# A change to a kernel

A Trainium2 kernel in Tile. Each change is traced through the code before it is run; then its result is given, and at the end why.

## The inputs

From the reference program:

~~~python
D_MODEL = 1024
BATCH = 1
SEQ = 1024
DEPTH = 1
CHUNK = 64
Q_BLOCK = 128
HEAD_DIM_A = 64
N_HEADS_A = D_MODEL // (2 * HEAD_DIM_A)
ATTN_WIDTH = N_HEADS_A * 2 * HEAD_DIM_A
ROPE_THETA = 10000.0
POOL_WINDOWS = (2, 4, 8, 16)
POOL_GROUPS = len(POOL_WINDOWS)
POOL_WIDTH = D_MODEL // 2
POOL_GROUP_DIM = POOL_WIDTH // POOL_GROUPS
N_BRANCHES = 2
IN_WIDTH = 3 * ATTN_WIDTH + POOL_WIDTH + N_BRANCHES * D_MODEL
SPLIT_POINTS = (ATTN_WIDTH, 2 * ATTN_WIDTH, 3 * ATTN_WIDTH, 3 * ATTN_WIDTH + POOL_WIDTH)
N_GROUPS = 4
EXPERTS_PER_GROUP = 8
N_EXPERTS = N_GROUPS * EXPERTS_PER_GROUP
TOP_K = 2
EXPERT_FF = D_MODEL // 2
MOE_BLOCK = 256
LN_EPS = 1e-5
RMS_EPS = 1e-5
ALPHA = (2.0 * DEPTH) ** 0.25
BETA = (8.0 * DEPTH) ** -0.25
NEG_INF = -1e30
kernel_name = 'hybrid_diffattn_pool_hmoe_deepnorm'
_first_inputs = setup_inputs
_narrow_inputs = setup_inputs
~~~

The reference program's inputs, by name, type and shape:

~~~text
x: float32 [1, 1024, 1024]
positions: int32 [1, 1024]
w_in: float32 [1, 1024, 5632]
gate_bias: float32 [1, 2048]
lam_vecs: float32 [1, 4, 64]
subln_gain: float32 [1, 128]
w_pool: float32 [1, 4, 128, 128]
pool_scale: float32 [1, 512]
w_branch_a: float32 [1, 1024, 1024]
w_branch_b: float32 [1, 512, 1024]
w_out: float32 [1, 1024, 1024]
ln1_gain: float32 [1, 1024]
ln1_bias: float32 [1, 1024]
w_router_group: float32 [1, 1024, 4]
b_router_group: float32 [1, 4]
w_router_expert: float32 [1, 1024, 32]
b_router_expert: float32 [1, 32]
w_gate_up: float32 [1, 32, 1024, 1024]
w_down: float32 [1, 32, 512, 1024]
ln2_gain: float32 [1, 1024]
ln2_bias: float32 [1, 1024]
~~~

## The kernel

This version passes the check below. Parts that the changes do not touch are left out, as marked.

~~~python
import math
from collections import deque
from contextlib import ExitStack
from functools import partial
import numpy as np
import concourse.bass as bass
import concourse.tile as tile
from concourse import mybir
F32 = mybir.dt.float32
F32R = mybir.dt.float32r
BF = mybir.dt.bfloat16
I32 = mybir.dt.int32
AF = mybir.ActivationFunctionType
OP = mybir.AluOpType
AX = mybir.AxisListType
IO = bass.IndirectOffsetOnAxis
DRAM = bass.MemoryType.DRAM
PSUM = bass.MemoryType.PSUM
T = 1024
D = 1024
NH = 8
NE = 32
CAP = 96
NBLK = -(-T // CAP)
ROWS = NBLK * CAP
MAXB = 2 * T // CAP
ALPHA = 2.0 ** 0.25
LAMBDA_INIT = 0.8 - 0.6 * math.exp(-0.3 * 0)
EPS = 1e-5
MAGIC = 1.5 * 2.0 ** 23
NEG = -1e30
BIG = 1e30
RS_BITS, RS_C, RS_K = float(0x5F1FFFF9), 2.38924456, 1 / 0.703952253
PE_N = 0.4167
LN2 = math.log(2.0)
W_BUFS = 5
NS = 15
NS2 = 9
NM = 1
M_AT = (13,)
WH_BUFS = 5
XT_BUFS = 1
HT_BUFS = 1
Y_BUFS = 2
NXG = 4
ROPE_POOL = (1,)
SQ_HI = 1
SQ_LO = 1
MEAN_LAG = 1
B = tuple(2300.0 + 550.0 * i for i in range(8))
FR = (0.5, 0.25, 0.25)
S5_LATE = ((32, "turn", 6),)
S5 = {
    1: (),
    2: ((13, "turn", 0), (15, "route", 0)),
    3: ((1, "turn", 1), (3, "route", 1), (8, "places", 0), (11, "turn", 2), (13, "place", 0), (13, "route", 2), (14, "places", 1)),
    4: ((2, "place", 1), (4, "places", 2), (10, "turn", 3), (10, "place", 2), (12, "route", 3)),
    5: ((3, "places", 3), (10, "turn", 4), (10, "place", 3), (12, "route", 4)),
    7: ((3, "places", 4), (10, "turn", 5), (10, "place", 4), (12, "route", 5), (21, "places", 5), (26, "place", 5)) + S5_LATE,
}
S5_END = (("logits", 6), ("route", 6), ("turn", 7), ("weights", 6), ("logits", 7), ("route", 7), ("places", 6), ("weights", 7), ("place", 6), ("places", 7), ("place", 7))
Y_OUT = (6, 7)
COMB = ()
M4 = 4
LN2_ORDER = tuple(range(8))
DVE_STATS = (0, 4)
LN2_LAST = 7
C_ID = 0
C_IOTA, C_FREQ, C_RCNT, C_P, C_DOWN, C_PAY, C_N = 128, 224, 225, 241, 242, 250, 314
P_GB, P_SUB, P_PS, P_N = 0, 16, 17, 21
def constants():
    c = np.zeros((128, C_N), np.float32)
    c[:, C_ID:C_ID + 128] = np.eye(128)
    c[:, C_IOTA:C_IOTA + CAP] = np.arange(CAP)
    freq = (np.float64(10000.0) ** (-np.arange(32, dtype=np.float64) * (2.0 / 64))).astype(np.float32)
    c[:, C_FREQ] = np.tile(freq, 4)
    c[:, C_RCNT:C_RCNT + 16] = 1.0 / np.arange(1, 17)
    c[:, C_P] = np.arange(128)
    c[:, C_DOWN:C_DOWN + 8] = 8 - np.arange(8)
    tok = np.arange(128)[:, None, None] + 128 * np.arange(8)[:, None]
    for i, v in ((0, tok), (1, tok), (3, tok + 1)):
        c[:, C_PAY:].reshape(128, 8, 2, 4)[..., i] = v
    return c
def table():
    t = np.zeros((NE, NBLK, CAP, 4), np.float32)
    t[..., 0] = 4 * T
    t[..., 1] = 4 * T
    return t.reshape(NE * ROWS, 4)
def body(tc, ctx, A, out):
    nc = tc.nc
    PE, ACT, DVE, POOL, SP = nc.tensor, nc.scalar, nc.vector, nc.gpsimd, nc.sync
    cp = ctx.enter_context(tc.tile_pool(name="cp", bufs=1))
    S = ctx.enter_context(tc.tile_pool(name="S", bufs=NS))
    smp = tc.tile_pool(name="sm", bufs=1)
    sm = smp.__enter__()
    dr = ctx.enter_context(tc.tile_pool(name="dr", bufs=1, space=DRAM))
    uid = [0]
    ph3 = tc.tile_pool(name="ph3", reuse_waits="tile", bufs=1)
    ph = {"ph3": ph3.__enter__()}
    def nm(s):
        uid[0] += 1
        return f"{s}{uid[0]}"
    def slot(shape, dt, name):
        return S.tile([128] + shape, dt, name=nm(name), tag="S", bufs=NS)
    def slot2(shape, dt, name):
        return ph["S2"].tile([128] + shape, dt, name=nm(name), tag="S2", bufs=NS2)
    def raw4(shape, name="raw", dt=F32):
        return sm.tile([128] + shape, dt, name=nm(name), tag="raw4", bufs=2)
    def st(shape, name="st", dt=F32):
        return sm.tile([128] + shape, dt, name=nm(name), tag="st", bufs=8)
    def os_(shape, name="os", dt=F32):
        return ph["ph3"].tile([128] + shape, dt, name=nm(name), tag="os" if len(shape) < 2 else "os2", bufs=6 if len(shape) < 2 else 1)
    def tiny(shape, name, dt=F32, bufs=2):
        return (ph["S2"] if "S2" in ph else sm).tile([128] + shape, dt, name=nm(name), tag="t_" + name, bufs=bufs)
    def r(ap):
        return ap.bitcast(F32)
    def split(hi, lo, src):
        ACT.copy(hi, src)
        DVE.tensor_sub(lo, src, r(hi))
    def rsqrt_steps(y, x, q):
        return [
            lambda: (ACT.activation(y, x.bitcast(I32), AF.Exp, scale=-0.5 * LN2 / 2 ** 23, bias=rs_b),
                     ACT.activation(q, y, AF.Square)),
            lambda: (DVE.tensor_mul(x, x, q), DVE.scalar_tensor_tensor(q, x, -4.2, x, op0=OP.add, op1=OP.mult)),
            lambda: (DVE.scalar_tensor_tensor(q, q, 7.0, x, op0=OP.add, op1=OP.mult),
                     DVE.scalar_tensor_tensor(y, q, -7.0, y, op0=OP.add, op1=OP.mult)),
        ]
    def mm3(ps, a, b, start, stop):
        PE.matmul(ps, a[0], b[0], start=start, stop=False)
        PE.matmul(ps, a[0], b[1], start=False, stop=False)
        PE.matmul(ps, a[1], b[0], start=False, stop=stop)
    cst = cp.tile([128, C_N], F32, name="cst")
    par = cp.tile([128, P_N], F32, name="par")
    ident = cst[:, C_ID:C_ID + 128]
    eps = cp.tile([128, 1], F32, name="eps")
    DVE.memset(eps, EPS)
    rs_b = cp.tile([128, 1], F32, name="rs_b")
    DVE.memset(rs_b, 0.5 * LN2 * (127 - 0.0430))
    gain8 = cp.tile([128, 1], F32, name="gain8")
    neglam = cp.tile([128, 1], F32, name="neglam")
    RQ = [dr.tile([4, 32, 6, T], F32, name=f"RQ{p}") for p in range(4)]
    RK = [dr.tile([4, 32, 4, T], F32, name=f"RK{p}") for p in range(4)]
    RV = [dr.tile([2, T, 256], F32, name=f"RV{p}") for p in range(4)]
    OT = [dr.tile([128, 2, T], F32, name=f"OT{h}") for h in range(6)]
    Z = [dr.tile([128, T], F32, name=f"Z{m}") for m in range(8)]
    G0 = [dr.tile([128, T], F32, name=f"G0{m}") for m in range(8)]
    X1 = dr.tile([T, D], F32, name="X1")
    Y = dr.tile([T, D], F32, name="Y")
    TAB = dr.tile([NE * ROWS, 4], F32, name="TAB")
    order = A["order"]
    where = {k: i for i, k in enumerate(order)}
    n_half = 2 * where["wo", 0] + W_BUFS
    raws, halves = {}, {}
    state = {"conv": 0, "fill": 0.0}
    def w_load(i):
        if i < len(order) and i not in raws:
            raws[i] = raw4([1024], "wraw")
            SP.dma_start(raws[i], A["w1"][i])
    def w_ahead(n):
        while state["conv"] < min(n, n_half):
            j = state["conv"]
            w_load(j // 2)
            t = sm.tile([128, 2, 512], F32R, name=nm("w"), tag="w", bufs=W_BUFS)
            split(t[:, 0], t[:, 1], raws[j // 2][:, 512 * (j % 2):512 * (j % 2) + 512])
            halves[j] = t
            state["conv"] = j + 1
            if j % 2:
                w_load(j // 2 + 1)
                w_load(j // 2 + 2)
    def wt(key, j):
        i = 2 * where[key] + j
        w_ahead(i + 1)
        return halves[i].rearrange("p h (a b) -> p h a b", a=2 if key[0] == "v" else 4)
    def w_done(key, j):
        i = 2 * where[key] + j
        halves.pop(i)
        w_ahead(i + 1 + W_BUFS)
    xT = []
    ps1 = tc.tile_pool(name="ps1", reuse_waits="tile", bufs=8, space=PSUM)
    p1 = ps1.__enter__()
    pu = [[p1.tile([128, 512], F32, name=f"pu{m}{h}", tag="u", bufs=8) for h in range(2)] for m in range(4)]
    tabs = slot([2, T], F32, "tabs")
    tt = slot([2, T], F32, "tt")
    pf = slot([2, T], F32, "pf")
    for k in range(8):
        xr = raw4([T], "xr")
        SP.dma_start(xr, A["xT"][k])
        ur = st([512], "ur")
        SP.dma_start(ur, A["wu"][k])
        xt = slot([2, T], F32R, "xT")
        split(xt[:, 0], xt[:, 1], xr)
        xT.append(xt)
        uh, ul = st([512], "uh", F32R), st([512], "ul", F32R)
        split(uh, ul, ur)
        for m in range(4):
            for h in range(2):
                c, t = slice(m * 128, m * 128 + 128), slice(h * 512, h * 512 + 512)
                mm3(pu[m][h], (uh[:, c], ul[:, c]), (xt[:, 0, t], xt[:, 1, t]), k == 0, k == 7)
        if k == 1:
            lam_v = st([256], "lam_v")
            ACT.dma_start(cst, A["cst"])
            ACT.dma_start(par, A["par"])
            ACT.dma_start(lam_v, bass.AP(tensor=A["lam"].tensor, offset=0, ap=[[0, 128], [1, 256]]))
            ACT.dma_start(pf[:, 1].bitcast(I32), bass.AP(tensor=A["pos"].tensor, offset=0, ap=[[0, 128], [1, T]]))
            DVE.tensor_scalar(gain8, par[:, P_SUB:P_SUB + 1], (1.0 - LAMBDA_INIT) * -5.0 / 16, None, op0=OP.mult)
    w_ahead(W_BUFS)
    uT = [slot([2, T], F32, "uT") for _ in range(2)]
    for m in range(4):
        for h in range(2):
            ACT.copy(uT[m // 2][:, m % 2, h * 512:h * 512 + 512], pu[m][h])
    ps1.__exit__(None, None, None)
    DVE.tensor_copy(pf[:, 0], pf[:, 1].bitcast(I32))
# ... lines 213 to 217 left out
    PI = 3.1415925
# ... lines 219 to 221 left out
        DVE.tensor_scalar(n, n, MAGIC, MAGIC, op0=OP.add, op1=OP.subtract)
# ... lines 223 to 238 left out
    DVE.tensor_scalar(neglam, neglam, LAMBDA_INIT, None, op0=OP.subtract)
    cosT, sinT = tabs[:, 0], tabs[:, 1]
    cur = {"f": 0}
    def F(shape, name="f"):
        n = cur["f"] = cur["f"] + 1
        settle(("f", n - cur["nF"]))
        return cur["F"].tile([128] + shape, F32, name=nm(name), tag="F", bufs=cur["nF"])
    post = deque()
    def later(f, *tags):
        post.append((f, tags))
    soon = deque()
    def tick(n=1):
        while n > 0 and (post or soon):
            if soon:
                soon.popleft()()
            else:
                post.popleft()[0]()
            n -= 1
    def settle(tag=None):
        while any(tag is None or tag in x[1] for x in post):
            tick()
# ... lines 260 to 272 left out
            def done(ps=ps, tp=tp):
                hi, lo = st([2, 256], "vh", F32R), st([2, 256], "vl", F32R)
                split(hi, lo, ps)
                for j, x in enumerate((hi, lo)):
                    SP.dma_start(RV[p][j, tp * 256:tp * 256 + 256].rearrange("(s q) c -> q s c", s=2), r(x))
            later(done, ("f", cur["f"]), ("v", p))
    def rows(ps, key, h, act, last):
        t = slice(h * 512, h * 512 + 512)
        for k in range(8):
            w = wt(key, k // 4)
            mm3(ps, (w[:, 0, k % 4], w[:, 1, k % 4]), (act[k][:, 0, t], act[k][:, 1, t]), k == 0, k == 7)
            if last and k % 4 == 3:
                w_done(key, k // 4)
            if k % 2:
                yield 6 * 512 * PE_N
    def g_qk(p, which):
        R, q = (RQ[p], True) if which == "q" else (RK[p], False)
# ... lines 290 to 296 left out
            def mulA(j, tab, pA=pA, o=o):
                o[j] = st([512], "o")
                DVE.tensor_mul(o[j], pA, tab)
# ... lines 300 to 304 left out
            def mulB(j, tab, pB=pB, o=o):
                x = st([512], "x")
                DVE.tensor_mul(x, pB, tab)
                e = POOL if j in ROPE_POOL and p else DVE
                (e.tensor_add if j else e.tensor_sub)(o[j], o[j], x)
            def out(j, o=o, t=t):
                hi, lo = st([512], "rh", F32R), st([512], "rl", F32R)
                if q:
                    ACT.activation(hi, o[j], AF.Copy, scale=0.125)
                    DVE.scalar_tensor_tensor(lo, o[j], 0.125, r(hi), op0=OP.mult, op1=OP.subtract)
                else:
                    split(hi, lo, o[j])
                for b, x in ((j, hi), (2 + j, lo)) + (((4 + j, hi),) if q else ()):
                    SP.dma_start(R[:, :, b, t].rearrange("j r t -> (j r) t"), r(x))
# ... lines 319 to 368 left out
            def done(ps=ps, t=t):
                o = st([512], "go")
                ACT.activation(o, ps, AF.Identity, bias=par[:, P_GB + m:P_GB + m + 1])
                SP.dma_start(G0[m][:, t], o)
# ... lines 373 to 386 left out
    def run(*gens):
        for g in gens:
            for _ in g:
                tick()
    def load_k(h, m):
        Kt[h, m] = ph["ph3"].tile([128, T], F32R, name=nm("K"), tag="K", bufs=3)
        POOL.dma_start(Kt[h, m], RK[h // 2][2 * (h % 2) + m].rearrange("r b t -> (r b) t"))
    def load_q(h, half):
        Qt[h, half] = slot([2, 2, 512], F32R, "Q")
        b = RQ[h // 2]
        for m in range(2):
            for o in range(2):
                POOL.dma_start(Qt[h, half][:, o, m], b[2 * (h % 2) + m, :, 2 * o:2 * o + 4, half * 512:half * 512 + 512])
    def load_v(h):
        Vt[h] = slot([2, 8, 128], F32R, "V")
        for j in range(2):
            POOL.dma_start(Vt[h][:, j], RV[h // 2][j].rearrange("(k q) c -> q k c", q=128)[:, :, (h % 2) * 128:(h % 2) * 128 + 128])
    Kt, Qt, Vt, oT = {}, {}, {}, {}
    pooled, mixed, sig = [], [], {}
    ps2 = tc.tile_pool(name="ps2", reuse_waits="tile", bufs=8, space=PSUM)
# ... lines 407 to 426 left out
    tri = cp.tile([128, 128], BF, name="tri")
    one = cp.tile([128, 128], BF, name="one")
    cum = cp.tile([128, NE], BF, name="cum")
    first = cp.tile([128, 2, NE], F32, name="first")[:CAP]
    DVE.memset(first, 0.0)
    entry = cp.tile([128, 8, 2], I32, name="entry")
    io = slot([128], F32, "io")
    POOL.iota(io, pattern=[[1, 128]], base=0, channel_multiplier=0, allow_small_or_imprecise_dtypes=True)
    DVE.tensor_scalar(tri, io, cst[:, C_P:C_P + 1], None, op0=OP.is_gt)
    mean_w = cp.tile([128, 128], F32R, name="mean_w")
# ... lines 437 to 439 left out
    ps3 = tc.tile_pool(name="ps3", reuse_waits="tile", bufs=1, space=PSUM)
# ... lines 441 to 443 left out
    def fill(ns):
        state["fill"] += ns
        while state["fill"] > 0 and fq:
            try:
                state["fill"] -= next(fq[0])
                tick()
            except StopIteration:
                fq.pop(0)
        if not fq:
            tick(2)
    done = set()
    def tracked(key, g):
        yield from g
        done.add(key)
    def need(key):
        while key not in done:
            fill(500.0)
        settle(key)
        state["fill"] = min(state["fill"], 0.0)
    Pt, stat = {}, {}
    def score(h, i, m):
        W = 128 * (i + 1)
        if m == 0:
            Pt[h, i] = [ph["ph3"].tile([128, T], F32, name=nm("P"), tag="P", bufs=5) for _ in range(2)]
# ... lines 468 to 471 left out
        ps = p3.tile([128, T], F32, name=nm("ps"), tag="S", bufs=2)
# ... lines 473 to 479 left out
    def weigh(h, i):
        W = 128 * (i + 1)
        p, st_ = Pt[h, i], stat[h, i]
        DVE.reciprocal(st_[:, 2:4], st_[:, 2:4])
        DVE.tensor_mul(st_[:, 3:4], st_[:, 3:4], neglam)
        ACT.activation(p[1][:, :W], p[1][:, :W], AF.Copy, scale=st_[:, 3:4])
        if i in COMB:
            ACT.activation(p[0][:, :W], p[0][:, :W], AF.Copy, scale=st_[:, 2:3])
    def combine(h, i):
        W = 128 * (i + 1)
        p, st_ = Pt[h, i], stat.pop((h, i))
        if i in COMB:
            POOL.tensor_add(p[0][:, :W], p[0][:, :W], p[1][:, :W])
            return
        DVE.scalar_tensor_tensor(p[0][:, :W], p[0][:, :W], st_[:, 2:3], p[1][:, :W], op0=OP.mult, op1=OP.add)
    aT = {}
    def transp(h, i, g):
        p = Pt[h, i][0]
        pr, odd = i // 2, i % 2
# ... lines 499 to 505 left out
        ps = p3.tile([128, 4, 128], F32, name=nm("tp"), tag="T", bufs=1)
# ... lines 507 to 511 left out
    def av(h, pr):
        while soon:
            tick()
        o = p3.tile([128, 2, 256], F32, name=nm("po"), tag="O", bufs=1)
# ... lines 516 to 524 left out
        def halves_():
            if SQ_HI == 0:
                POOL.tensor_copy(sq[:, 0], q)
            elif SQ_HI == 1:
                ACT.activation(sq[:, 0], o[:, 0], AF.Square)
            else:
                DVE.tensor_copy(sq[:, 0], q)
            (DVE if SQ_LO else POOL).tensor_sub(sq[:, 1], q, r(sq[:, 0]))
        def mean():
            for j in range(2):
                PE.matmul(o[:, 1], mean_w, sq[:, j], start=j == 0, stop=j == 1)
            ACT.activation(x, o[:, 1], AF.Identity, bias=eps)
        def done():
            of = os_([256], "of")
            DVE.scalar_tensor_tensor(of, o[:, 0], gain8, y, op0=OP.mult, op1=OP.mult)
            if h >= 6:
                if pr == 0:
                    oT[h] = slot([2, T], F32R, "oT")
                split(oT[h][:, 0, t], oT[h][:, 1, t], of)
            else:
                hl = [os_([256], "ohl", F32R) for _ in range(2)]
                split(hl[0], hl[1], of)
                for j in range(2):
                    SP.dma_start(OT[h][:, j, t], r(hl[j]))
        soon.extend([halves_] + [lambda: None] * MEAN_LAG + [mean] + rsqrt_steps(y, x, q) + [done])
    steps = [(h, i) for h in range(NH) for i in range(8)]
    for q in range(1, 4):
        fq += [g_qk(q, "q"), tracked(("k", q), g_qk(q, "k")), tracked(("v", q), g_v(q))]
    fq += [g_gate(m, 0) for m in range(8)]
    for s in range(-2, len(steps)):
        h, i = steps[max(s, 0)]
        b = B[i]
        if s >= 0 and h < NH - 1:
# ... lines 558 to 565 left out
            if i == 7:
                if h % 2:
                    need(("v", q))
                load_v(h + 1)
        n1 = steps[s + 1] if 0 <= s + 1 < len(steps) else None
        n2 = steps[s + 2] if 0 <= s + 2 < len(steps) else None
        if s < 0:
            score(*n2, 0)
# ... lines 574 to 600 left out
    s2 = tc.tile_pool(name="S2", reuse_waits="tile", bufs=1)
    ph["S2"] = s2.__enter__()
    mg = {}
    def load_gz(m):
        g, z = slot2([T], F32, "g"), slot2([T], F32, "gz")
        SP.dma_start(g, G0[m])
        SP.dma_start(z, Z[m])
        ACT.activation(g, g, AF.Sigmoid)
        return g, z
    def merged(m, q):
        b = 4 if q < 3 else 2
        if m % b == 0:
            mg[m // b, q] = (slot if q < 3 else slot2)([b, 2, 256], F32R, "mg")
        return mg[m // b, q][:, m % b]
    for h in range(6):
        oT[h] = slot([2, T], F32R, "oT")
        POOL.dma_start(oT[h], OT[h])
    gz = {0: load_gz(0)}
    for m in range(8):
        if m < 7:
            gz[m + 1] = load_gz(m + 1)
        if m == M4:
            ps3.__exit__(None, None, None)
            ps4 = tc.tile_pool(name="ps4", reuse_waits="tile", bufs=8, space=PSUM)
            cur.update(F=ps4.__enter__(), nF=8)
        for h in range(2):
            t = slice(h * 512, h * 512 + 512)
            if m % 3 == 0 or m >= M4:
                ps = F([512], "pa")
            else:
                if h == 0:
                    pa = p3.tile([128, T], F32, name=nm("pa"), tag="S", bufs=2)
# ... lines 633 to 645 left out
    for i in range(4, 8):
        whole[i] = slot([2, D], F32R, "wo")
        if i % 2 == 0:
            raw = slot([2, 1024], F32, "wraw")
        raws[where["wo", i]] = raw[:, i % 2]
        SP.dma_start(raw[:, i % 2], A["w1"][where["wo", i]])
    for i in range(8):
        b = where["wo", i]
        for h in range(2):
            k, n = i // 4 * 4 + i % 2 * 2 + h, i // 2 % 2
            c = slice(h * 512, h * 512 + 512)
            if i > 3:
                wo[k, n] = whole[i][:, 0, c], whole[i][:, 1, c]
                split(*wo[k, n], raws[b][:, c])
            elif 2 * b + h in halves:
                wo[k, n] = halves[2 * b + h][:, 0], halves[2 * b + h][:, 1]
            else:
                w_load(b)
                wo[k, n] = st([512], "wo", F32R), st([512], "wo", F32R)
                split(*wo[k, n], raws[b][:, c])
    lnp = [slot2([D], F32, "lnp") for _ in range(2)]
    for j in range(2):
        SP.dma_start(lnp[j], bass.AP(tensor=A["ln"].tensor, offset=j * D, ap=[[0, 128], [1, D]]))
    ps5 = tc.tile_pool(name="ps5", reuse_waits="tile", bufs=1, space=PSUM)
    p5 = ps5.__enter__()
    def layer_norm(tiny, x, bs, y, g, b):
        mv = tiny([2], "mv")
        DVE.bn_aggr(mv, bs)
        v = tiny([4], "v")
        DVE.tensor_scalar(v[:, 0:1], mv[:, 1:2], EPS, None, op0=OP.add)
        steps = rsqrt_steps(v[:, 1:2], v[:, 0:1], v[:, 2:3])
        steps[0]()
        DVE.scalar_tensor_tensor(x, x, mv[:, 0:1], g, op0=OP.subtract, op1=OP.mult)
        steps[1]()
        steps[2]()
        DVE.tensor_scalar(v[:, 1:2], v[:, 1:2], -5.0 / 16, None, op0=OP.mult)
        for c in (slice(0, 512), slice(512, 1024)):
            DVE.scalar_tensor_tensor(y[:, c], x[:, c], v[:, 1:2], b[:, c], op0=OP.mult, op1=OP.add)
    wr = ph["S2"].tile([128, 8, 36], F32, name="wr")
    br = ph["S2"].tile([128, 36], F32, name="br")
    SP.dma_start(wr, A["wr"])
    SP.dma_start(br, bass.AP(tensor=A["br"].tensor, offset=0, ap=[[0, 128], [1, 36]]))
    down8, slots = cst[:, C_DOWN:C_DOWN + 8], cst[:, C_IOTA:C_IOTA + CAP]
    scat = []
    def turned(x):
        xT1 = raw4([8, 128], "xT1")
        for g in range(2):
            px = p5.tile([128, 4, 128], F32, name=nm("px"), tag="X", bufs=2)
            for k in range(4):
                PE.transpose(px[:, k], x[:, (4 * g + k) * 128:(4 * g + k) * 128 + 128], ident)
            ACT.copy(xT1[:, 4 * g:4 * g + 4], px)
        return xT1
    def logits(xT1):
        pr = p5.tile([128, 512], F32, name=nm("pr"), tag="R", bufs=2)
        for k in range(8):
            PE.matmul(pr[:, :36], xT1[:, k], wr[:, k], start=k == 0, stop=k == 7)
        lg = tiny([36], "lg")
        DVE.tensor_add(lg, pr[:, :36], br)
        return lg, pr
    def route(j, lg, pr):
        s = tiny([16], "s")
        gm, ngm, sg = (s[:, i:i + 1] for i in range(3))
        DVE.tensor_reduce(gm, lg[:, 0:4], AX.X, OP.max)
        DVE.tensor_scalar(ngm, gm, -1.0, None, op0=OP.mult)
        eg, G = tiny([4], "eg"), tiny([4], "G")
        ACT.activation(eg, lg[:, 0:4], AF.Exp, bias=ngm, accum_out=sg)
        le, to = lg[:, 4:36].rearrange("p (g e) -> p g e", g=4), lambda v: v[:, :, None].to_broadcast([128, 4, 8])
        mx, f, oh, t = tiny([2, 4], "mx"), tiny([2, 4], "f"), tiny([2, 4, 8], "oh"), tiny([2, 4, 8], "t", bufs=1)
        tg, fg = tiny([4], "tg"), tiny([1], "fg")
        DVE.tensor_reduce(mx[:, 0], le, AX.X, OP.max)
        DVE.scalar_tensor_tensor(tg, lg[:, 0:4], gm, down8[:, :4], op0=OP.is_equal, op1=OP.mult)
        for k in range(2):
            v = t[:, k]
            DVE.tensor_tensor(v, le, to(mx[:, k]), op=OP.is_equal)
            DVE.tensor_mul(v, v, down8[:, None, :].to_broadcast([128, 4, 8]))
            if k == 0:
                DVE.tensor_reduce(fg, tg, AX.X, OP.max)
                DVE.tensor_scalar(G, tg, fg, None, op0=OP.is_equal)
            DVE.tensor_reduce(f[:, k], v, AX.X, OP.max)
            DVE.tensor_tensor(oh[:, k], v, to(f[:, k]), op=OP.is_equal)
            if k == 0:
                big = tiny([4, 8], "big", bufs=1)
                DVE.scalar_tensor_tensor(big, oh[:, 0], NEG, le, op0=OP.mult, op1=OP.add)
                le = big
                DVE.tensor_reduce(mx[:, 1], le, AX.X, OP.max)
        M = tiny([2, NE], "M")
        for k in range(2):
            DVE.tensor_tensor(M[:, k].rearrange("p (g e) -> p g e", g=4), to(G), oh[:, k], op=OP.mult)
        Ms = tiny([NE], "Ms", BF)
        DVE.tensor_add(Ms, M[:, 0], M[:, 1])
        return M, Ms, pr, s, mx, G, eg
    def weights(j, s, mx, G, eg):
        gm, ngm, sg, me, gp, m1, m2, nm1, e2, w = (s[:, i:i + 1] for i in range(10))
        eq = tiny([2, 4], "eq", bufs=1)
        for k, m in enumerate((m1, m2)):
            DVE.scalar_tensor_tensor(eq[:, k], mx[:, k], 1.0, G, op0=OP.mult, op1=OP.mult, accum_out=m)
        DVE.tensor_reduce(me, eg, AX.X, OP.max)
        DVE.reciprocal(sg, sg)
        DVE.tensor_mul(gp, me, sg)
        DVE.tensor_scalar(nm1, m1, -1.0, None, op0=OP.mult)
        ACT.activation(e2, m2, AF.Exp, bias=nm1)
        DVE.tensor_scalar(w, e2, 1.0, None, op0=OP.add)
        DVE.reciprocal(w, w)
        DVE.tensor_mul(pay[:, j, 0, 2:3], w, gp)
        DVE.tensor_mul(pay[:, j, 1, 2:3], pay[:, j, 0, 2:3], e2)
    def places(j, M, Ms, pr):
        pp = pr[:, 256:288]
        PE.matmul(pp, tri, Ms, start=True, stop=False)
        PE.matmul(pp, one, cum, start=False, stop=True)
        oh = st([2, CAP + 2 * NE], "ohr")
        at = tiny([2], "at")
        for k in range(2):
            DVE.tensor_scalar(oh[:, k, CAP:CAP + NE], M[:, k], pay[:, j, 0, 3:4], None, op0=OP.mult)
            DVE.tensor_scalar(oh[:, k, CAP + NE:], M[:, k], pay[:, j, k, 2:3], None, op0=OP.mult)
        for k in range(2):
            t = tiny([NE], "pt", bufs=1)
            DVE.scalar_tensor_tensor(t, M[:, k], 1.0, pp, op0=OP.mult, op1=OP.mult, accum_out=at[:, k:k + 1])
        for k in range(2):
            DVE.tensor_scalar(oh[:, k, :CAP], slots, at[:, k:k + 1], None, op0=OP.is_equal)
        DVE.tensor_add(cum, cum, Ms)
        return M, pr, oh, at
    def place(j, M, pr, oh, at):
        pf = pr[:CAP, 384:448]
        for k in range(2):
            PE.matmul(pf, oh[:, k, :CAP], oh[:, k, CAP:], start=k == 0, stop=k == 1)
        DVE.tensor_add(first, first, pf.rearrange("p (c e) -> p c e", c=2))
        sf = tiny([2], "sf")
        for k in range(2):
            t = tiny([NE], "pt", bufs=1)
            DVE.scalar_tensor_tensor(t, M[:, k], float(ROWS), cst[:, C_IOTA:C_IOTA + NE], op0=OP.mult, op1=OP.mult,
                                     accum_out=sf[:, k:k + 1])
        DVE.tensor_add(entry[:, j], sf, at)
    def store_rows(j):
        for k in range(2):
            q = POOL.indirect_dma_start(out=TAB, out_offset=IO(ap=entry[:, j, k:k + 1], axis=0), in_=pay[:, j, k], in_offset=None,
                                        bounds_check=NE * ROWS - 1, oob_is_err=False)
            for o in scat:
                tc.declare_no_dep(q.ins, o.ins, reason="other rows of the table")
            scat.append(q)
    tl = [{} for _ in range(8)]
    def begin(j):
        xx = tl[j]["x"] = slot2([D], F32, "xx")
        POOL.dma_start(xx, A["x"][j * 128:j * 128 + 128])
        tl[j]["w"] = [p5.tile([128, 512], F32, name=nm("pw"), tag="W", bufs=4) for _ in range(2)]
        tl[j]["s"] = tiny([12], "bs")
    def mix(j, k, n):
        t = slice((j % 2) * 128, (j % 2) * 128 + 128)
        b = 4 if j < 6 else 2
        d = mg[k // b, j // 2][:, k % b]
        mm3(tl[j]["w"][n], (d[:, 0, t], d[:, 1, t]), wo[k, n], k == 0, k == 7)
    def residual(j, n):
        c, x = slice(n * 512, n * 512 + 512), tl[j]["x"]
        DVE.scalar_tensor_tensor(x[:, c], x[:, c], ALPHA, tl[j]["w"][n], op0=OP.mult, op1=OP.add)
        DVE.bn_stats(tl[j]["s"][:, 6 * n:6 * n + 6], x[:, c])
    def norm(j):
        x = tl[j]["x"]
        layer_norm(tiny, x, tl[j]["s"], x, *lnp)
        POOL.dma_start(X1[j * 128:j * 128 + 128], x)
    def step(what, j):
        if what == "turn":
            x = tl[j]["x"]
            tl[j]["t"] = turned(x)
            y = slot2([D], F32, "yy") if j in Y_OUT else x
            POOL.tensor_scalar(y, x, ALPHA, None, op0=OP.mult)
            POOL.dma_start(Y[j * 128:j * 128 + 128], y)
        elif what == "route":
            if "l" not in tl[j]:
                tl[j]["l"] = logits(tl[j]["t"])
            tl[j]["m"] = route(j, *tl[j]["l"])
            if j < 6:
                weights(j, *tl[j]["m"][3:])
        elif what == "logits":
            tl[j]["l"] = logits(tl[j]["t"])
        elif what == "weights":
            weights(j, *tl[j]["m"][3:])
        elif what == "places":
            tl[j]["p"] = places(j, *tl[j]["m"][:3])
        else:
            place(j, *tl[j]["p"])
            if j < 6:
                store_rows(j)
    with tc.manual_schedule(engines={mybir.EngineType.PE, mybir.EngineType.Activation}):
        for group in ((0, 1), (2,), (3,), (4,), (5,), (6, 7)):
            for j in group:
                begin(j)
            todo = list(S5[group[-1]])
            i = 0
            for n in range(2):
                for j in group:
                    for k in range(8):
                        while todo and todo[0][0] <= i:
                            step(*todo.pop(0)[1:])
                        mix(j, k, n)
                        i += 1
                    if i == 32:
                        for s_ in todo:
                            step(*s_[1:])
                    residual(j, n)
                    if n:
                        norm(j)
        for what, j in S5_END:
            step(what, j)
    ps5.__exit__(None, None, None)
    s2.__exit__(None, None, None)
    smp.__exit__(None, None, None)
    mo = ctx.enter_context(tc.tile_pool(name="mo", reuse_waits="tile", bufs=1))
    p6p = tc.tile_pool(name="ps6", reuse_waits="tile", bufs=1, space=PSUM)
    p6 = p6p.__enter__()
    def mt(shape, name, dt, bufs):
        return mo.tile([128] + shape, dt, name=nm(name), tag=name, bufs=bufs)
    def rt(shape, name, dt, bufs):
        return mt(shape, name, dt, bufs)[:CAP]
    def pt(shape, name, bufs, rows=128):
        return p6.tile([128] + shape, F32, name=nm(name), tag=name, bufs=bufs)[:rows]
    def extra(shape, name, dt=F32):
        return mo.tile([128] + shape, dt, name=nm(name), tag="M", bufs=NM)
    idx = rt([2, NE], "idx", I32, 1)
    tok, wgt = first[:, 0], first[:, 1]
    def rows_at(c, pad):
        no = rt([NE], "no", F32, 3)
        DVE.tensor_scalar(no, tok, 0.0, pad, op0=OP.is_equal, op1=OP.mult)
        DVE.scalar_tensor_tensor(idx[:, c], tok, -1.0, no, op0=OP.add, op1=OP.add)
    rows_at(1, pay[:CAP, 0, 0, 3:4])
    xgs = [rt([D], f"xg{i}", F32, 1) for i in range(NXG)]
    def turn_to(n, name):
        return mt([2, n, CAP], name, F32R, {8: XT_BUFS, 4: HT_BUFS}[n])
    def transposes(src, n):
        ps = []
        for g in range(0, n, 4):
            ps.append(pt([4, CAP], "X", 3))
            for k in range(4):
                PE.transpose(ps[-1][:, k], src[:, (g + k) * 128:(g + k) * 128 + 128], ident[:CAP, :CAP])
        return ps
    def taken(t, g, p):
        split(t[:, 0, 4 * g:4 * g + 4], t[:, 1, 4 * g:4 * g + 4], p)
# ... lines 881 to 883 left out
    def ahead(n):
        while len(pieces) < min(n, len(stream)):
            i = len(pieces)
            e, c = stream[i]
            w = slot([4, 512], F32, "we") if i % (NS + NM) not in M_AT else extra([4, 512], "we")
            q = SP.dma_start(w, A["we"][expert[e], c].rearrange("p (k n) -> p k n", k=4))
            tc.keep_in_program_order(q)
            pieces[e, c] = w
# ... lines 892 to 894 left out
    def split_next():
        if state["split"] < len(parts):
            e, c, g = parts[state["split"]]
            state["split"] += 1
            ahead(stream.index((e, c)) + 1)
            h = mt([2, 2, 512], "wh", F32R, WH_BUFS)
            split(h[:, 0], h[:, 1], pieces[e, c][:, 2 * g:2 * g + 2])
            ring.append(h)
    def put(n, f, *a):
        todo.setdefault(state["used"] + n, []).append(partial(f, *a))
    def product(ps, x, c, k0):
        for g in range(2):
            h = ring.popleft()
            for i in range(2):
                k = k0 + 2 * g + i
                mm3(ps, (x[:, 0, k], x[:, 1, k]), (h[:, 0, i], h[:, 1, i]), k == 0, k == (3 if c >= 4 else 7))
            state["used"] += 1
            split_next()
            for f in todo.pop(state["used"], ()):
                f()
# ... lines 915 to 917 left out
    def gather(e):
        x = xgs[e % NXG]
        q = POOL.indirect_dma_start(out=x, out_offset=None, in_=X1, in_offset=IO(ap=idx[:, int(e < NXG), expert[e]:expert[e] + 1], axis=0),
                                bounds_check=T - 1, oob_is_err=False)
        gat.append(q)
        return x
    def gu_half(x, c):
        ps = pt([512], "gu", 3, CAP)
        product(ps, x, c, 0)
        product(ps, x, c + 1, 4)
        return ps
    def scatter(e, y):
        q = POOL.indirect_dma_start(out=Y, out_offset=IO(ap=idx[:, 0, expert[e]:expert[e] + 1], axis=0), in_=y, in_offset=None,
                                    bounds_check=T - 1, oob_is_err=False, compute_op=OP.add)
        for i, o in enumerate(ysc):
            if i % 4 != e % 4:
                tc.declare_no_dep(q.ins, o.ins, reason="another group's rows of Y")
        ysc.append(q)
    def weighted(e, y, n, d):
        ACT.activation(y[:, n * 512:n * 512 + 512], d, AF.Copy, scale=wgt[:, expert[e]:expert[e] + 1])
        if n:
            scatter(e, y)
    def down(e, hT):
        y = rt([D], "y", F32, Y_BUFS)
        for n in range(2):
            d = pt([512], "dn", 2, CAP)
            product(d, hT, 4 + n, 0)
            put(1, weighted, e, y, n, d)
    def count():
# ... lines 947 to 949 left out
        nb, end = v[:, 0:1], v[:, 1:2]
        PE.matmul(pc[:NE, 0:1], cum, one[:, 0:1], start=True, stop=True)
        yield
        DVE.tensor_scalar(nb, pc[:NE, 0:1], 1.0 / CAP, -0.5 - 0.5 / CAP, op0=OP.mult, op1=OP.add)
        DVE.tensor_scalar(nb, nb, MAGIC, MAGIC, op0=OP.add, op1=OP.subtract)
        DVE.tensor_scalar(nb, nb, 0.0, None, op0=OP.max)
        DVE.tensor_copy(b[:, 2 * NE:], nb)
        yield
        PE.matmul(pc[:NE, 1:2], tri[:NE, :NE], b[:, 2 * NE:], start=True, stop=True)
        yield
        DVE.tensor_add(end, pc[:NE, 1:2], nb)
# ... lines 961 to 963 left out
        yield
        PE.matmul(po, one[:NE, 0:1], b, start=True, stop=True)
        yield
        DVE.tensor_copy(ovi, po)
# ... lines 968 to 970 left out
    def overflow(x, ovi):
        n_more = nc.values_load(ovi[0:1, 2 * NE:], min_val=0, max_val=MAXB)
        with tc.For_i(0, n_more, 1) as i:
# ... lines 974 to 979 left out
            DVE.tensor_copy(ri, rows_[:, 0:2])
            POOL.indirect_dma_start(out=x, out_offset=None, in_=X1, in_offset=IO(ap=ri[:, 0:1], axis=0),
                                    bounds_check=T - 1, oob_is_err=False)
            def flat(src, n, name):
                t = slot([n, CAP], F32, name)
                for g in range(0, n, 4):
                    p = pt([4, CAP], "X", 3)
                    for k in range(4):
                        PE.transpose(p[:, k], src[:, (g + k) * 128:(g + k) * 128 + 128], ident[:CAP, :CAP])
                    ACT.copy(t[:, g:g + 4], p)
                return t
            def whole(ps, x, c, k0, last):
                w = slot([4, 512], F32, "we")
                SP.dma_start(w, A["we"][bass.ds(e, 1), c].rearrange("a p (k n) -> p (a k) n", k=4))
                for k in range(4):
                    PE.matmul(ps, x[:, k0 + k], w[:, k], start=k0 + k == 0, stop=k0 + k == last)
# ... lines 996 to 1018 left out
    with tc.manual_schedule(engines={mybir.EngineType.PE, mybir.EngineType.Activation, mybir.EngineType.DVE}):
# ... lines 1020 to 1025 left out
        for e in range(NE):
# ... lines 1027 to 1038 left out
            if e + 1 < NE:
                x = turn_to(8, "xT")
                for i, p in enumerate(transposes(gx.pop(e + 1), 8)):
                    if e:
                        put(1 + i, taken, x, i, p)
                    else:
                        taken(x, i, p)
            put(3 if 0 < e < NE - 1 else 1, DVE.tensor_mul, h, h, u)
            if e:
                down(e - 1, hT)
# ... lines 1049 to 1054 left out
    ov = found[-1]
    ln2 = slot([2, D], F32, "ln2")
    for j in range(2):
        SP.dma_start(ln2[:, j], bass.AP(tensor=A["ln"].tensor, offset=(2 + j) * D, ap=[[0, 128], [1, D]]))
    overflow(xgs[0], ov)
    zs = []
    for j in range(8):
        if j % 2 == 0:
            zp = slot([2, D], F32, "z")
        zs.append(zp[:, j % 2])
        SP.dma_start(zs[j], Y[j * 128:j * 128 + 128])
    ACT.activation(ln2[:, 0], ln2[:, 0], AF.Copy, scale=-5.0 / 16)
    warm = mt([1], "warm", F32, 1)
    ACT.activation(warm, eps, AF.Exp)
    os, vs = {}, {}
    def sums(j, i):
        if j not in DVE_STATS:
            v, o = vs[j], os[j // 2][:, j % 2]
            if i == 0:
                ACT.activation(o, zs[j], AF.Copy, scale=1.0 / D, accum_out=v[:, 0:1])
            else:
                ACT.activation(o, zs[j], AF.Square, bias=v[:, 0:1], scale=-1.0, accum_out=v[:, 4:5])
    def variance(j):
        z, v = zs[j], vs[j]
        var = v[:, 1:2]
        if j in DVE_STATS:
            b = mt([12], "bn", F32, 2)
            for h in range(2):
                DVE.bn_stats(b[:, 6 * h:6 * h + 6], z[:, 512 * h:512 * h + 512])
            DVE.bn_aggr(v[:, 0:2], b)
            DVE.tensor_scalar(var, var, EPS, None, op0=OP.add)
        else:
            DVE.tensor_scalar(var, v[:, 4:5], 1.0 / D, EPS, op0=OP.mult, op1=OP.add)
    def halves(j):
        n = 2 if j == LN2_LAST else 1
        return [slice(i * (D // n), (i + 1) * (D // n)) for i in range(n)]
    def first_root(j):
        v = vs[j]
        vs[j, "r"] = steps = rsqrt_steps(v[:, 2:3], v[:, 1:2], v[:, 3:4])
        steps[0]()
    def centred(j):
        DVE.scalar_tensor_tensor(zs[j], zs[j], vs[j][:, 0:1], ln2[:, 0], op0=OP.subtract, op1=OP.mult)
    def finish(j):
        o, y = os[j // 2][:, j % 2], vs[j][:, 2:3]
        for s in vs[j, "r"][1:]:
            s()
        for c in halves(j):
            DVE.scalar_tensor_tensor(o[:, c], zs[j][:, c], y, ln2[:, 1, c], op0=OP.mult, op1=OP.add)
            SP.dma_start(out[j * 128:j * 128 + 128, c], o[:, c])
    for j in range(8):
        if j % 2 == 0:
            os[j // 2] = slot([2, D], F32, "o")
        vs[j] = mt([5], "v", F32, 8)
    with tc.manual_schedule(engines={mybir.EngineType.Activation, mybir.EngineType.DVE}):
# ... lines 1109 to 1124 left out
def arrange(x, positions, w_in, gate_bias, lam_vecs, subln_gain, w_pool, pool_scale, w_branch_a, w_branch_b, w_out,
            ln1_gain, ln1_bias, w_router_group, b_router_group, w_router_expert, b_router_expert, w_gate_up, w_down,
            ln2_gain, ln2_bias):
    a = lambda v: np.asarray(v)
    x, w_in = a(x)[0], a(w_in)[0]
    blocks, order = [], []
    def add(key, w):
        order.append(key)
        blocks.append(np.ascontiguousarray(w).reshape(128, 1024))
    def cols(w, c):
        return w[:, c].reshape(-1, 128, len(c)).transpose(1, 0, 2)
    r32 = np.arange(32)
    def qk(p, which):
        base = 0 if which == "q" else 1024
        for j in range(2):
            c = np.concatenate([base + (2 * p + m // 2) * 128 + (m % 2) * 64 + 32 * j + r32 for m in range(4)])
            add(("qk", p, which, j), cols(w_in, c))
    def v(p):
        w = cols(w_in, 2048 + p * 256 + np.arange(256))
        for j in range(2):
            add(("v", p, j), w[:, 4 * j:4 * j + 4])
    def gate(col, m):
        add(("g", col, m), cols(w_in, 3584 + col * 1024 + m * 128 + np.arange(128)))
    v(0)
    qk(0, "q")
    qk(0, "k")
    wp = a(w_pool)[0].transpose(1, 0, 2).reshape(128, 512)
    add(("wp", 0), np.concatenate([wp, np.zeros_like(wp)], 1))
    wb, wa, wo = a(w_branch_b)[0], a(w_branch_a)[0], a(w_out)[0]
    for m in range(8):
        gate(1, m)
        if m % 2 == 0:
            add(("wb", m // 2), np.stack([cols(wb, (m + i) * 128 + np.arange(128)) for i in range(2)], 1))
    for p in range(1, 4):
        qk(p, "q")
        qk(p, "k")
        v(p)
    for m in range(8):
        gate(0, m)
    for m in range(8):
        add(("wa", m), cols(wa, m * 128 + np.arange(128)))
    for k0 in (0, 4):
        for n in range(2):
            w = cols(wo, n * 512 + np.arange(512))
            for k in (k0, k0 + 2):
                add(("wo", k0 + 2 * n + k // 2 % 2), w[:, k:k + 2])
    par = np.zeros((128, P_N), np.float32)
    par[:, P_GB:P_GB + 16] = a(gate_bias)[0].reshape(16, 128).T
    par[:, P_SUB] = a(subln_gain)[0]
    par[:, P_PS:P_PS + 4] = a(pool_scale)[0].reshape(4, 128).T
    br = np.concatenate([a(b_router_group)[0], a(b_router_expert)[0]])[None]
    wr = np.concatenate([a(w_router_group)[0], a(w_router_expert)[0]], 1).reshape(8, 128, 36).transpose(1, 0, 2)
    gu, dn = a(w_gate_up)[0], a(w_down)[0]
    gu = gu.reshape(NE, 2, 4, 128, 2, 512).transpose(0, 4, 1, 3, 2, 5).reshape(NE, 4, 128, 2048)
    dn = dn.reshape(NE, 4, 128, 2, 512).transpose(0, 3, 2, 1, 4).reshape(NE, 2, 128, 2048)
    return dict(
        x=np.ascontiguousarray(x), xT=np.ascontiguousarray(x.T).reshape(8, 128, T), pos=a(positions).reshape(1, T),
        wu=np.ascontiguousarray(w_in[:, 3072:3584]).reshape(8, 128, 512), w1=np.stack(blocks), par=par,
        lam=a(lam_vecs).reshape(1, 256), cst=constants(), tab=table(), wr=np.ascontiguousarray(wr), br=br,
        ln=np.stack([a(ln1_gain)[0], a(ln1_bias)[0], a(ln2_gain)[0], a(ln2_bias)[0]]),
        we=np.concatenate([gu, dn], 1),
    ), order
def kernel(**inputs):
    import concourse.bacc as bacc
    from concourse.bass_utils import run_bass_kernel_spmd
    nc = bacc.Bacc("TRN2", target_bir_lowering=False, num_devices=1)
    arrays, order = arrange(**inputs)
    A, feed = {"order": order}, {}
    for name, a in arrays.items():
        feed[f"in_{name}_dram"] = a
        A[name] = nc.dram_tensor(f"in_{name}_dram", a.shape, mybir.dt.from_np(a.dtype), kind="ExternalInput").ap()
    out = nc.dram_tensor("out_0_dram", (T, D), F32, kind="ExternalOutput").ap()
    with tile.TileContext(nc) as tc, ExitStack() as ctx:
        body(tc, ctx, A, out)
    res = run_bass_kernel_spmd(nc, [feed], core_ids=[0])
    return res.results[0]["out_0_dram"].reshape(1, T, D)
~~~

## The check

Each version is built for the chip and then run in the instruction-level simulator with its race detector on. The run must end, and the outputs must be finite and agree with the reference within bounds. A version can fail by a data race, a semaphore race, a deadlock, NaN or inf, wrong values, a read of memory that it has not written, or a refusal by the build. The simulator fills memory that was never written with NaN and refuses most reads of bytes that still belong to an earlier tile. Tile gives a tile its slot at its first write; tiles of one tag take their slots in the order in which the code first writes them, while other ready work may be reordered; a deadlock over slots is found when the kernel is built.

## Change 1, to the kernel above

~~~diff
--- before.py
+++ after.py
@@ -49,16 +49,16 @@
 MEAN_LAG = 1
 B = tuple(2300.0 + 550.0 * i for i in range(8))
 FR = (0.5, 0.25, 0.25)
-S5_LATE = ((32, "turn", 6),)
 S5 = {
-    1: (),
-    2: ((13, "turn", 0), (15, "route", 0)),
-    3: ((1, "turn", 1), (3, "route", 1), (8, "places", 0), (11, "turn", 2), (13, "place", 0), (13, "route", 2), (14, "places", 1)),
-    4: ((2, "place", 1), (4, "places", 2), (10, "turn", 3), (10, "place", 2), (12, "route", 3)),
-    5: ((3, "places", 3), (10, "turn", 4), (10, "place", 3), (12, "route", 4)),
-    7: ((3, "places", 4), (10, "turn", 5), (10, "place", 4), (12, "route", 5), (21, "places", 5), (26, "place", 5)) + S5_LATE,
+    1: ((8, "router", 0),),
+    2: ((3, "turn", 0), (5, "turn", 1), (8, "route", 0), (11, "route", 1)),
+    3: ((2, "places", 0), (3, "turn", 2), (6, "place", 0), (7, "route", 2), (9, "places", 1), (13, "place", 1), (15, "places", 2)),
+    4: ((3, "turn", 3), (5, "place", 2), (6, "route", 3), (15, "places", 3)),
+    5: ((3, "turn", 4), (5, "place", 3), (6, "route", 4), (15, "places", 4)),
+    6: ((3, "turn", 5), (5, "place", 4), (6, "route", 5), (15, "places", 5)),
+    7: ((3, "turn", 6), (5, "place", 5), (6, "route", 6), (10, "half", 7), (15, "places", 6)),
 }
-S5_END = (("logits", 6), ("route", 6), ("turn", 7), ("weights", 6), ("logits", 7), ("route", 7), ("places", 6), ("weights", 7), ("place", 6), ("places", 7), ("place", 7))
+S5_END = (("turn", 7), ("place", 6), ("logits", 7), ("norm", 7), ("route", 7), ("weights", 7), ("places", 7), ("place", 7))
 Y_OUT = (6, 7)
 COMB = ()
 M4 = 4
@@ -67,7 +67,7 @@
 LN2_LAST = 7
 C_ID = 0
 C_IOTA, C_FREQ, C_RCNT, C_P, C_DOWN, C_PAY, C_N = 128, 224, 225, 241, 242, 250, 314
-P_GB, P_SUB, P_PS, P_N = 0, 16, 17, 21
+P_GB, P_SUB, P_PS, P_LN, P_N = 0, 16, 17, 21, 37
 def constants():
     c = np.zeros((128, C_N), np.float32)
     c[:, C_ID:C_ID + 128] = np.eye(128)
@@ -668,39 +668,44 @@
         SP.dma_start(lnp[j], bass.AP(tensor=A["ln"].tensor, offset=j * D, ap=[[0, 128], [1, D]]))
     ps5 = tc.tile_pool(name="ps5", reuse_waits="tile", bufs=1, space=PSUM)
     p5 = ps5.__enter__()
-    def layer_norm(tiny, x, bs, y, g, b):
-        mv = tiny([2], "mv")
-        DVE.bn_aggr(mv, bs)
-        v = tiny([4], "v")
-        DVE.tensor_scalar(v[:, 0:1], mv[:, 1:2], EPS, None, op0=OP.add)
-        steps = rsqrt_steps(v[:, 1:2], v[:, 0:1], v[:, 2:3])
-        steps[0]()
-        DVE.scalar_tensor_tensor(x, x, mv[:, 0:1], g, op0=OP.subtract, op1=OP.mult)
-        steps[1]()
-        steps[2]()
-        DVE.tensor_scalar(v[:, 1:2], v[:, 1:2], -5.0 / 16, None, op0=OP.mult)
-        for c in (slice(0, 512), slice(512, 1024)):
-            DVE.scalar_tensor_tensor(y[:, c], x[:, c], v[:, 1:2], b[:, c], op0=OP.mult, op1=OP.add)
+    ACT.activation(lnp[0], lnp[0], AF.Copy, scale=-5.0 / 16)
     wr = ph["S2"].tile([128, 8, 36], F32, name="wr")
     br = ph["S2"].tile([128, 36], F32, name="br")
+    wc = ph["S2"].tile([128, 36], F32, name="wc")
     SP.dma_start(wr, A["wr"])
     SP.dma_start(br, bass.AP(tensor=A["br"].tensor, offset=0, ap=[[0, 128], [1, 36]]))
+    wgb = slot([704], F32, "wgb")
+    w72, ones = wgb[:, :576].rearrange("p (k n) -> p k n", k=8), wgb[:, 576:]
+    POOL.memset(ones, 1.0)
+    for k in range(8):
+        g, b = (par[:, P_LN + 8 * i + k:P_LN + 8 * i + k + 1] for i in range(2))
+        POOL.tensor_scalar(w72[:, k, :36], wr[:, k], g, 5.0 / 16, op0=OP.mult, op1=OP.mult)
+        POOL.tensor_scalar(w72[:, k, 36:], wr[:, k], b, None, op0=OP.mult)
+    POOL.tensor_copy(wr, w72[:, :, :36])
+    def router():
+        pr = p5.tile([128, 512], F32, name=nm("pr"), tag="R", bufs=2)
+        for k in range(8):
+            PE.matmul(pr[:, :72], ones, w72[:, k], start=k == 0, stop=k == 7)
+        DVE.tensor_copy(wc, pr[:, :36])
+        DVE.tensor_add(br, br, pr[:, 36:72])
     down8, slots = cst[:, C_DOWN:C_DOWN + 8], cst[:, C_IOTA:C_IOTA + CAP]
     scat = []
-    def turned(x):
-        xT1 = raw4([8, 128], "xT1")
-        for g in range(2):
-            px = p5.tile([128, 4, 128], F32, name=nm("px"), tag="X", bufs=2)
-            for k in range(4):
-                PE.transpose(px[:, k], x[:, (4 * g + k) * 128:(4 * g + k) * 128 + 128], ident)
-            ACT.copy(xT1[:, 4 * g:4 * g + 4], px)
-        return xT1
-    def logits(xT1):
+    def turn(j, g):
+        x = tl[j]["x"]
+        if "t" not in tl[j]:
+            tl[j]["t"] = raw4([8, 128], "xT1")
+        px = p5.tile([128, 4, 128], F32, name=nm("px"), tag="X", bufs=2)
+        for k in range(4):
+            PE.transpose(px[:, k], x[:, (4 * g + k) * 128:(4 * g + k) * 128 + 128], ident)
+        ACT.copy(tl[j]["t"][:, 4 * g:4 * g + 4], px)
+    def logits(j):
         pr = p5.tile([128, 512], F32, name=nm("pr"), tag="R", bufs=2)
         for k in range(8):
-            PE.matmul(pr[:, :36], xT1[:, k], wr[:, k], start=k == 0, stop=k == 7)
+            PE.matmul(pr[:, :36], tl[j]["t"][:, k], wr[:, k], start=k == 0, stop=k == 7)
         lg = tiny([36], "lg")
-        DVE.tensor_add(lg, pr[:, :36], br)
+        mean, root = tl[j]["r"]
+        DVE.scalar_tensor_tensor(lg, wc, mean, pr[:, :36], op0=OP.mult, op1=OP.subtract)
+        DVE.scalar_tensor_tensor(lg, lg, root, br, op0=OP.mult, op1=OP.add)
         return lg, pr
     def route(j, lg, pr):
         s = tiny([16], "s")
@@ -797,25 +802,43 @@
         c, x = slice(n * 512, n * 512 + 512), tl[j]["x"]
         DVE.scalar_tensor_tensor(x[:, c], x[:, c], ALPHA, tl[j]["w"][n], op0=OP.mult, op1=OP.add)
         DVE.bn_stats(tl[j]["s"][:, 6 * n:6 * n + 6], x[:, c])
+    def stats(j):
+        mv, v = tiny([2], "mv"), tiny([3], "v")
+        DVE.bn_aggr(mv, tl[j]["s"])
+        DVE.tensor_scalar(v[:, 0:1], mv[:, 1:2], EPS, None, op0=OP.add)
+        for s_ in rsqrt_steps(v[:, 1:2], v[:, 0:1], v[:, 2:3]):
+            s_()
+        tl[j]["r"] = mv[:, 0:1], v[:, 1:2]
     def norm(j):
         x = tl[j]["x"]
-        layer_norm(tiny, x, tl[j]["s"], x, *lnp)
+        mean, root = tl[j]["r"]
+        DVE.scalar_tensor_tensor(x, x, mean, lnp[0], op0=OP.subtract, op1=OP.mult)
+        for c in (slice(0, 512), slice(512, 1024)):
+            DVE.scalar_tensor_tensor(x[:, c], x[:, c], root, lnp[1][:, c], op0=OP.mult, op1=OP.add)
         POOL.dma_start(X1[j * 128:j * 128 + 128], x)
+        y = slot2([D], F32, "yy") if j in Y_OUT else x
+        POOL.tensor_scalar(y, x, ALPHA, None, op0=OP.mult)
+        POOL.dma_start(Y[j * 128:j * 128 + 128], y)
     def step(what, j):
-        if what == "turn":
-            x = tl[j]["x"]
-            tl[j]["t"] = turned(x)
-            y = slot2([D], F32, "yy") if j in Y_OUT else x
-            POOL.tensor_scalar(y, x, ALPHA, None, op0=OP.mult)
-            POOL.dma_start(Y[j * 128:j * 128 + 128], y)
+        if what == "router":
+            router()
+        elif what == "half":
+            turn(j, 0)
+        elif what == "turn":
+            for g in range(int(j == 7), 2):
+                turn(j, g)
+            if j < 7:
+                norm(j)
+        elif what == "norm":
+            norm(j)
         elif what == "route":
             if "l" not in tl[j]:
-                tl[j]["l"] = logits(tl[j]["t"])
+                tl[j]["l"] = logits(j)
             tl[j]["m"] = route(j, *tl[j]["l"])
-            if j < 6:
+            if j < 7:
                 weights(j, *tl[j]["m"][3:])
         elif what == "logits":
-            tl[j]["l"] = logits(tl[j]["t"])
+            tl[j]["l"] = logits(j)
         elif what == "weights":
             weights(j, *tl[j]["m"][3:])
         elif what == "places":
@@ -825,7 +848,7 @@
             if j < 6:
                 store_rows(j)
     with tc.manual_schedule(engines={mybir.EngineType.PE, mybir.EngineType.Activation}):
-        for group in ((0, 1), (2,), (3,), (4,), (5,), (6, 7)):
+        for group in ((0, 1), (2,), (3,), (4,), (5,), (6,), (7,)):
             for j in group:
                 begin(j)
             todo = list(S5[group[-1]])
@@ -842,7 +865,7 @@
                             step(*s_[1:])
                     residual(j, n)
                     if n:
-                        norm(j)
+                        stats(j)
         for what, j in S5_END:
             step(what, j)
     ps5.__exit__(None, None, None)
@@ -1171,6 +1194,8 @@
     par = np.zeros((128, P_N), np.float32)
     par[:, P_GB:P_GB + 16] = a(gate_bias)[0].reshape(16, 128).T
     par[:, P_SUB] = a(subln_gain)[0]
+    for i, v in enumerate((ln1_gain, ln1_bias)):
+        par[:, P_LN + 8 * i:P_LN + 8 * i + 8] = a(v)[0].reshape(8, 128).T
     par[:, P_PS:P_PS + 4] = a(pool_scale)[0].reshape(4, 128).T
     br = np.concatenate([a(b_router_group)[0], a(b_router_expert)[0]])[None]
     wr = np.concatenate([a(w_router_group)[0], a(w_router_expert)[0]], 1).reshape(8, 128, 36).transpose(1, 0, 2)
~~~

### Trace

1. The hunks in order.
 - S5 and S5_END: new step tables with kinds "router", "half" and "norm"; key 6 is added and S5_LATE goes.
 - P_LN = 21, P_N = 37: `par` grows by 16 columns.
 - Setup: `layer_norm` goes; `lnp[0]` is scaled in place on ACT; new `wc` in pool S2; `wgb` takes a tag "S" slot; POOL fills `w72` and `ones` and rewrites `wr`; `router()` uses one "R" bank.
 - `turn(j, g)` replaces `turned`; `logits(j)` works on x before the norm.
 - `stats` and `norm` are split; `tiny` "v" has 3 columns; the Y write moves into `norm`.
 - `step`, the grouping (6,) then (7,), and the `stats(j)` call after the residual.
 - `arrange` fills par columns 21 to 36.

2. Does every step in the tables run? A single-tile group checks `todo[0][0] <= i` for i = 0..15, and the largest entry is 15, so none is dropped. Group (0, 1) runs i = 0..31, and `router` at 8 fires. Keys 1 to 7 cover every `group[-1]`. Counting tiles: turn 0 to 6, then half 7 and turn 7; route 0 to 7; places 0 to 7 in rising order, so `cum` grows in token order; place 0 to 7. Every `places` follows its `route`; for example, route 2 is at 7 and places 2 at 15. Weights 7 precedes places 7. `store_rows` keeps `j < 6`, and tiles 6 and 7 are stored outside the printed lines, as before the change.

3. The algebra. `rsqrt_steps` leaves root = -16/5 of the true r, since the old code multiplied it by -5/16. Now `lnp[0]` = -5/16 g, so `norm` gives (x-mean)·(-5/16 g)·root + b = (x-mean) g r + b. For logits: `wr` = 5/16·g·w, `wc` = 5/16·Σgw, and lg = (wc·mean - pr)·root + br = (-5/16)(Σxgw - meanΣgw)(-16/5)r + br, with br already holding +Σbw. Signs and factors agree.

4. Is the column sum whole? `w72` is 576 = 8·72 columns and `ones` is 704 - 576 = 128 columns. `PE.matmul(pr[:, :72], ones, w72[:, k])` sums over partitions into all 128 rows, and k = 0..7 accumulates with start only at 0. Columns 0..35 are gain terms and 36..71 bias terms, matching `tensor_copy(wc, pr[:, :36])` and `tensor_add(br, br, pr[:, 36:72])`. The indices agree on layout: `wr` is reshape(8,128,36) transposed to [p, k], and par uses reshape(8,128).T, so both mean feature 128k+p. P_PS fills 17..20 and does not touch 21.

5. Does the loop variable `v` in `arrange` break the local function `v(p)`? Its calls `v(0)` and `v(p)` stand before `par` is built, and what follows does not call it. The body-level loop rebinds `g` and `b`; the printed closures define their own. `turned` and `layer_norm` have no remaining printed caller; part of the LN2 schedule is left out, but printed LN2 uses `first_root`, `centred` and `finish`.

6. Who writes `wr` before its reads? SP loads it; POOL reads it for both halves for eight k, then `POOL.tensor_copy(wr, w72[:, :, :36])` overwrites it. Each partition stays on its own Q7 core, and Tile records the RAW and WAR edges anyway. The POOL operands are SBUF only. The two DVE reads of `pr` take one PSUM tensor each, which the Trainium skill's PSUM page permits; `mean` and `root` are [128, 1] SBUF scalars. `par` arrives at k == 1 of the first phase.

7. Does transposing x before the norm race with it? For j < 7, `turn(j, g)` for both halves precedes `norm(j)` in code, so the in-place DVE write waits on PE's read. "half" 7 at i = 10 is the suspicious one: residual(7, 1) has not run. By then i = 8 has passed, so residual(7, 0) has been issued on columns 0..511. `turn(7, 0)` reads columns (0..3)·128, that is 0..511. Only finished columns are read. After the loop, turn 7 runs `range(1, 2)`, reading 512..1023 after residual(7, 1). Both halves land in the same `tl[7]["t"]` before logits 7.

8. Lifetimes of `mv` and `v`, two buffers each. stats(0) and stats(1) fill both; turn 0, turn 1, route 0 and route 1 (by i = 11 of group 2) consume them; stats(2) comes after i = 15. Later, one tile is live between stats(j) and route j in the next group. stats(7) comes after tile 6's uses at 3 and 6. Column 0:1 is x, 1:2 is y and 2:3 is q, so three columns suffice.

9. "R" banks, two. The router's bank is freed after its two DVE reads. pr0 and pr1 are taken in group 2; pr2 at group 3 i = 7 follows place 0 at 6. pr3 follows place 2 (5 before 6), and the same holds through tile 6. At the end, place 6 precedes logits 7. X has 2 banks and W has 4: eight in all. M, `at` and `s` also have at most two live: M2 is made at 7 after place 0 at 6, and at2 at 15 after place 1 at 13.

10. S2 slots, nine. The q = 3 merged tiles hold 4 and `lnp` holds 2, leaving 3. xx0, xx1 and xx2 fill them; turn 0 in group 2 runs norm(0) and both stores, so xx3 finds a slot. In group 6, xx5 and xx6 are live; turn 5 ends xx5. In group 7, xx6, xx7 and yy6 are three. yy7 follows in the tail, when xx6 is past its last reader. No cycle forms.

11. Tag "S", 15 slots. While `wgb` waits: six `mg` tiles, four `whole`, two raw pairs and `wgb` make 13. The eight `oT` tiles are released by matmuls that do not depend on `wgb`. PE reaches `router` in its fixed order only after POOL has filled `w72`, and POOL needs only that slot, `wr` and `par`. The later "we" stream asks for slots in order, and `wgb`'s last reader stands before it in the code. The raw4 pair holds xT1 of 0 and 1; turn 2 follows route 0 and finds one free.

12. Space during phase 5, per partition, with 32-byte rounding: S 122880; S2 slots 36864; sm 8192 + 16384 + 20480 = 45056; sum 204800. cp: 1280 + 160 (par) + 128 + 256 + 256 + 64 + 256 + 64 + 512 = 2976. S2 fixed: wr 1152, br 160, wc 160. tiny: 2·1184 + 544 = 2912. The total on the printed lines is 212160 against about 212,800, leaving about 650 bytes. The growth over the passing code is 64 + 160 = 224 bytes. Small tiles in left-out lines may add to this, so the margin is thin but positive on the printed lines.

13. Accuracy: the logits are now a difference of `wc*mean` and `pr`. The row mean is small beside the row's spread, the tiles are fp32, and the mean comes from bn_aggr, so cancellation is slight. The rounding difference could only flip near-tied experts.

14. Remaining edges: `POOL.dma_start(X1, x)` followed by the in-place `POOL.tensor_scalar(y, x, ...)` is a WAR that Tile orders by the DMA's completion. The `lnp[0]` scaling precedes every `norm` and follows its load by a tracked dependency.

15. Weighing: no certain fault was met. Residual risks are the thin margin with unseen small tiles, and the routing rounding. The riskiest new access is `turn(7, 0)` reading half-finished x, closed by `c = slice(n * 512, n * 512 + 512)` in residual. The forecast is that the version should pass.

Verdict before the run: it passes the check (chance of passing: 86 in 100).

### Result

The version passed the check. It also gave the right result on a Trainium2 chip.

## Why change 1 passed

A near version deadlocked:

~~~text
DeadlockException: Deadlock detected!
Tile pr1434_8630 (needed by I-8631, InstMatmult from kernel.py::704) is waiting for a slot of tag 'R' of pool 'ps5' (bufs=2); all of that tag's slots are held by pr1391_8425, pr1406_8490.
Tile xx1527_9134 (needed by I-9135, InstDMACopy from kernel.py::793) is waiting for a slot of tag 'S2' of pool 'S2' (bufs=9); all of that tag's slots are held by lnp1365_8177, lnp1366_8178, mg1287_7593, mg1304_7746, mg1326_7908, mg1345_8063, xx1423_8573, xx1465_8790, xx1496_8962.
If the tiles on a line above must be live at the same time, raise bufs= for their tag or give some of them another tag.
[cut]
~~~

From that version to this one:

~~~diff
--- before.py
+++ after.py
@@ -53,5 +53,5 @@
     1: ((8, "router", 0),),
     2: ((3, "turn", 0), (5, "turn", 1), (8, "route", 0), (11, "route", 1)),
-    3: ((2, "places", 0), (3, "turn", 2), (6, "route", 2), (6, "place", 0), (9, "places", 1), (13, "place", 1), (15, "places", 2)),
+    3: ((2, "places", 0), (3, "turn", 2), (6, "place", 0), (7, "route", 2), (9, "places", 1), (13, "place", 1), (15, "places", 2)),
     4: ((3, "turn", 3), (5, "place", 2), (6, "route", 3), (15, "places", 3)),
     5: ((3, "turn", 4), (5, "place", 3), (6, "route", 4), (15, "places", 4)),
@@ -59,5 +59,5 @@
     7: ((3, "turn", 6), (5, "place", 5), (6, "route", 6), (10, "half", 7), (15, "places", 6)),
 }
-S5_END = (("turn", 7), ("place", 6), ("logits", 7), ("norm", 7), ("route", 7), ("places", 7), ("weights", 7), ("place", 7))
+S5_END = (("turn", 7), ("place", 6), ("logits", 7), ("norm", 7), ("route", 7), ("weights", 7), ("places", 7), ("place", 7))
 Y_OUT = (6, 7)
 COMB = ()
~~~

The tightest place is tag "R" of `ps5`, with `bufs=2`. A tile's `pr` is taken in `logits` and lives until `place`, which puts its last matmul into `pr[:CAP, 384:448]` and reads it back. PE runs under `tc.manual_schedule`, so it keeps code order.

When group 3 starts, the banks of tiles 0 and 1 are both held. The passing table has `(6, "place", 0), (7, "route", 2)`: the last use of tile 0's bank is issued before tile 2's `logits` asks for one. Later groups keep that order with place 2, 3, 4 and 5 at 5 and the next route at 6, and S5_END has place 6 before logits 7.

The near version had `(6, "route", 2), (6, "place", 0)`. Tile 2's first matmul then waited for a bank whose release needed place 0's matmuls, behind it on PE. Counting the `nm` names gives pr1391 and pr1406 as tiles 0 and 1 and pr1434 as tile 2, which agrees with the message.

The same count makes the S2 waiter xx1527 tile 6, with xx1423, xx1465 and xx1496 as tiles 3, 4 and 5. That line is likely a consequence: with PE stopped, their readers never run.

The deciding rule comes from the message and the check's statement on slots. The manual order comes from the code.

The trace in hindsight. The forecast was right. Step 9 decided it: "pr2 at group 3 i = 7 follows place 0 at 6" is the exact line the near version lacked. The byte total of step 12 recounts to 212160 on the printed lines, leaving about 650. Step 15 ranks the early half turn as the riskiest access, while the near run shows that the R order is what broke; the fact itself was already closed in step 9. The result settles the space doubt of step 12, which rested partly on left-out lines, and for the tested inputs the rounding doubt of step 13, whose "The row mean is small" was a guess. The chip run, reported separately from the simulator, also gave the right result.

To carry over. When a step table under a manual PE order is rearranged, count for each PSUM tag which tiles are still before their last use at every new request, and check that the releasing step comes earlier in that order, even where both carry the same index.
